# A change to a kernel

A Trainium2 kernel in raw Bass. Each change is traced through the code before it is run; then its result is given, and at the end why.

## The inputs

From the reference program:

~~~python
D_MODEL = 1024
BATCH = 1
SEQ = 256
DEPTH = 2
HEAD_DIM = 64
ATT_HEADS = D_MODEL // 128
ATT_WIDTH = ATT_HEADS * HEAD_DIM
DILATED_CONFIGS = ((128, 1), (512, 4), (2048, 16))
BLOCK = 128
ROPE_THETA = 10000.0
RWKV_HEAD = 64
RWKV_HEADS = D_MODEL // 128
RWKV_WIDTH = RWKV_HEADS * RWKV_HEAD
DECAY_LORA = 64
AAA_LORA = 64
GATE_LORA = 128
RWKV_COLS = 3 * RWKV_WIDTH + DECAY_LORA + AAA_LORA + GATE_LORA
GMLP_CHUNK = 128
GMLP_GROUPS = 8
GMLP_WIDTH = D_MODEL // 2
GMLP_GROUP_DIM = GMLP_WIDTH // GMLP_GROUPS
N_BRANCH = 3
IN_COLS = 3 * ATT_WIDTH + RWKV_COLS + 2 * GMLP_WIDTH + N_BRANCH * D_MODEL
D_FF = 2816
CONV_WIDTH = 3
RMS_EPS = 1e-6
LN_EPS = 1e-5
GN_EPS = 64e-5
N_HEADS = 8
KV_HEADS = 2
GROUP = N_HEADS // KV_HEADS
Q_DIM = N_HEADS * HEAD_DIM
KV_DIM = KV_HEADS * HEAD_DIM
WINDOW = 128
NUM_BUCKETS = 32
MAX_DISTANCE = 128
CONV_DIM = 512
CONV_WIDTH_2 = 31
N_BRANCHES = 2
GATE_DIM = N_BRANCHES * D_MODEL
PLE_DIM = 256
NEG_INF = -1e9
def setup_inputs(seed=0):
    out = dict(first_inputs(seed))
    for name, value in second_inputs(seed + 1).items():
        if name != "x":
            out[name + "_2"] = value
    return out
def setup_inputs(seed=0):
    import zlib
    import numpy as np
    out = dict(_drawn_inputs(seed))
    spreads = {}
    factors = {'norm_mix': 3.244,
     'rwkv_w_up': 8.0,
     'rwkv_a0': 8.0,
     'rwkv_k_k': 6.893,
     'rwkv_k_a': 5.451,
     'rwkv_gn_w': 8.0,
     'rwkv_gn_b': 8.0,
     'gmlp_ln_g': 8.0,
     'gmlp_ln_b': 8.0,
     'gmlp_b_s': 6.561,
     'ffn_conv_b': 8.0,
     'rel_bias_2': 8.0,
     'norm_ffn1_2': 5.476,
     'norm_mix_2': 6.201,
     'q_norm_2': 8.0,
     'k_norm_2': 8.0,
     'sink_2': 8.0,
     'conv_b_2': 12.279,
     'conv_ln_g_2': 20.535,
     'conv_ln_b_2': 20.197,
     'norm_ffn2_2': 6.141,
     'norm_pe_2': 64.0}
    for name, (base, spread) in spreads.items():
        noise = np.random.default_rng([zlib.crc32(name.encode()), seed]).standard_normal(out[name].shape)
        drawn = base * np.exp(spread * noise) if base else spread * noise
        out[name] = __import__('jax').numpy.asarray(drawn.astype(out[name].dtype))
    for name, factor in factors.items():
        out[name] = (out[name] * factor).astype(out[name].dtype)
    return out
~~~

## The kernel

This version passes the check below. Parts that the changes do not touch are left out, as marked.

~~~python
import math
from contextlib import ExitStack
import numpy as np
import concourse.bass as bass
from concourse import mybir
from concourse.alu_op_type import AluOpType as ALU
ACT = mybir.ActivationFunctionType
AX = mybir.AxisListType
F32 = mybir.dt.float32
F32R = mybir.dt.float32r
MUL, ADD, SUB, MAX, MIN = ALU.mult, ALU.add, ALU.subtract, ALU.max, ALU.min
S = 256
D = 1024
KD = 8
FF = 2816
KF = 22
L = 2
BT = 8
FIRST = 16
# ... lines 20 to 27 stand in the diff
CB = BT * 128
RAW, HL, RAWA = 7, 5, 2
U0 = 16512
KB = 1024
I_RWKV = 1536
# ... lines 33 to 37 left out
PAR2 = [("norm_ffn1_2", 8), ("norm_mix_2", 8), ("q_norm_2", 1), ("k_norm_2", 1), ("conv_w_2", 124),
# ... lines 39 to 41 left out
def par_columns():
    at, n = {}, 0
# ... lines 44 to 48 left out
        at[name, 0] = (n, w)
# ... lines 50 to 55 left out
CSTC = {}
# ... lines 57 to 91 left out
    return np.ascontiguousarray(np.concatenate([c[n] for n, _ in CST], axis=1).astype(np.float32))
# ... lines 93 to 106 left out
    return oh, np.ascontiguousarray(np.repeat(valid, 8, axis=0)), flip
class Signal:
    def __init__(self, handle, step=1):
        self.handle, self.step, self.n, self.at = handle, step, 0, {}
# ... lines 111 to 113 left out
    def then_inc(self, sig, *names, frees=None):
        sig.n += sig.step
        for name in names:
            sig.at[name] = sig.n
        if frees is not None:
            self.banks.freed[frees] = (sig, names[0])
        if self.instruction is not None:
            self.instruction.then_inc(sig.handle, sig.step)
# ... lines 122 to 126 left out
        self.last, self.turn = [None] * len(self.aps), {}
    def take(self, pool, use):
        n = self.turn[pool] = (self.turn.get(pool, -1) + 1) % len(pool)
        before, self.last[pool[n]] = self.last[pool[n]], use
        self.of[use] = pool[n]
        return before
# ... lines 133 to 137 left out
    def wait_ge(self, sig, name=None):
        if name is None:
            v = sig.n
        else:
            assert self.e is None or name in sig.at, name
            v = sig.at.get(name, 0)
        if v > self.seen.get(id(sig), 0):
            self.seen[id(sig)] = v
            if self.e is not None:
                self.e.wait_ge(sig.handle, v)
# ... lines 148 to 151 left out
    def mm(self, out, l, r, start, stop):
        return self.done(lambda e: e.matmul(out, l, r, start=start, stop=stop, skip_group_check=True))
# ... lines 154 to 156 left out
    def tt(self, out, a, b, op):
        return self.done(lambda e: e.tensor_tensor(out, a, b, op))
# ... lines 159 to 183 left out
    def act(self, out, in_, f, bias=None, scale=1.0, acc=None):
        kw = {}
        if bias is not None:
            kw["bias"] = bias
        if acc is not None:
            kw["accum_out"] = acc
        return self.done(lambda e: e.activation(out, in_, f, scale=scale, **kw))
class Flow:
# ... lines 192 to 197 left out
    def tick(self):
        for name in reversed(list(self.sides)):
            if next(self.sides[name], "end") == "end":
                del self.sides[name]
    def tiles(self, n):
        for _ in range(n):
            self.n += 1
            if self.n % BT == 0:
                self.at_block(self.n // BT - 1)
                self.tick()
    def chain(self, name, steps, step, first=False):
        g = self.steps(steps, step)
        if first:
            self.sides = {name: g, **self.sides}
        else:
            self.sides[name] = g
# ... lines 214 to 224 left out
    def finish(self, name):
# ... lines 226 to 248 left out
def rwkv_steps(l):
# ... lines 250 to 253 left out
    for c in range(2):
# ... lines 255 to 259 left out
        s += [("u1", c), "next", ("u12", c), "next", ("u2", c), "next", ("y", c), "next"]
    return s + [("centre",), "next", ("var",), "next", ("out",), ("ys1",)]
def att1_steps(l):
    return [("scores", 0), "next", ("scores", 1), ("flag", ("qk free", l)), ("max", 0), "next", ("exp", 0), ("max", 1), "next",
            ("divide", 0), ("exp", 1), "next", ("divide", 1), "next", "next", ("turn", 0), "next", ("until", ("ys free", l)), ("out", 0),
            ("turn", 1), "next", ("out", 1)]
def att2_steps(l):
    s = ["next", "next"]
    for p in range(2):
        s += [("scores", p), "next", ("max", p)] + [("out", 0)] * p
        s += ["next", ("exp", p), "next", ("divide", p), "next", "next", ("turn", p), "next"]
    return s + [("out", 1)]
# ... lines 272 to 287 stand in the diff
def main_order():
    s = []
    for l in range(L):
# ... lines 291 to 300 left out
        s += [("qk", l, p) for p in range(4)] + [("v", l), ("attention1", l)]
        s += [("branch2", l, p) for p in range(4)] + [("flag", ("ys free", l)), ("until", ("qk free", l))]
        s += [("gate", l, 1, p) for p in range(4)] + [("finish", ("att1", l))]
        s += [("branch0", l, m) for m in range(8)] + [("finish", ("rwkv", l)), ("pause if", (l, 2))]
        s += [("branch1", l, p) for p in range(4)] + [("pause", False), ("need", l, 2), ("out half", l), ("pause if", (l, 4))]
        s += [("wout", l, p) for p in range(4)] + [("need", l, 3), ("need", l, 4), ("norm2", l), ("slow", True)]
# ... lines 307 to 315 stand in the diff
        s += [("ple", l, m) for m in range(8)]
    return s
ORDER = main_order()
MAIN, WIDE, GEN, ONE, STAT = (0, 1, 3), (0, 1, 4, 5, 6, 7), (4, 5, 6, 7), (2,), (3,)
CONV, ATT2 = (4,), (5, 6, 7, 2)
# ... lines 321 to 323 left out
def build(nc, T):
    ctx = ExitStack()
    order = []
    with ctx:
        cur = [U0]
        def place(name, cols, dt=F32, at=None, parts=128):
            if at is None:
                at = cur[0]
# ... lines 332 to 351 left out
        def un(a, n):
            return ar[:, a * 256:(a + n) * 256]
        def alias(name, a, n, dt=F32R):
            return place(name, n * 256, dt, at=base + a * KB)
        def t256(ap, k):
            return ap[k] if isinstance(ap, list) else ap[:, k * 256:(k + 1) * 256]
        def t512(ap, k):
            return ap[:, k * 512:(k + 1) * 512]
        def halves(ap, n):
            return [t256(ap, 2 * k) for k in range(n)], [t256(ap, 2 * k + 1) for k in range(n)]
        def C(name):
            a, w = CSTC[name]
            return cst[:, a:a + w]
        def P(name, l=0, j=0, n=1):
            a, w = PARC[name, l]
            return par[:, a + j:a + j + n]
# ... lines 368 to 378 left out
        ps = Banks([b[:, :] for b in bank])
        statb, adab = bank[3][:, :], bank[2][:, :]
        signals = []
        def signal(name, step=1):
            signals.append(Signal(ctx.enter_context(nc.semaphore(name)), step))
            return signals[-1]
        pe_main, v_main, a_main, g_main = (signal(f"{e}_main") for e in ("pe", "dve", "act", "pool"))
        pe_rw, v_rw, a_rw, g_rw = (signal(f"{e}_rwkv") for e in ("pe", "dve", "act", "pool"))
        pe_at, v_at, a_at, g_at = (signal(f"{e}_attention") for e in ("pe", "dve", "act", "pool"))
        pe_cv, v_cv, a_cv = (signal(f"{e}_conv") for e in ("pe", "dve", "act"))
# ... lines 389 to 395 left out
        d_crow, d_par0, d_par, d_cst0, d_cst1, d_cst, d_lora, d_small, d_b2, d_scr, d_p, d_pp, d_pq, d_out = (
# ... lines 397 to 455 left out
        qk, sw = un(0, 8), un(8, 4)
# ... lines 457 to 469 left out
        oneh, relb, vmask, fb = un(97, 2), un(99, 1), un(100, 2), un(102, 2)
        flip = un(61, 1)[:, 0:128]
        ftmp2 = [un(97 + 2 * i, 2) for i in range(4)]
        gated = [un(89, 2), un(91, 2)]
        qr, sq = un(0, 5), un(6, 5)
        Vt2 = un(5, 1)
        Cb = ar[:, 11 * 256:11 * 256 + 4 * 286].rearrange("p (m t) -> p m t", m=4)
        gA, gC = un(73, 8), un(89, 8)
        rcol = sml[:, 176:178]
        S_ = un(28, 8).rearrange("p (s T k) -> p s T k", s=4, T=2)
        S8 = S_.rearrange("p s T k -> p (s T) k")
# ... lines 481 to 487 stand in the diff
        def v4(ap):
            return ap.rearrange("p (m T) -> p m T", m=4)
# ... lines 490 to 493 left out
        def tensor_program(e):
            pe = Line(e, ps)
            def take(pool, use):
                before = ps.take(pool, use)
                if before in ps.freed:
                    pe.wait_ge(*ps.freed[before])
                return ps(use)
            f = Flow(nothing, nothing)
            def tile(keys):
                b, i = divmod(f.n, BT)
                n = len(keys)
                assert i + n <= BT
                if e is None:
                    order.extend(keys)
                pe.wait_ge(v_main, ("lo", b))
                f.n += n
                cols = slice(i * 128, (i + n) * 128)
                return hi[b % HL][:, cols], lo[b % RAW][:, cols], [("block", b)] if i + n == BT else []
# ... lines 512 to 518 left out
            def start():
                pairs = Z_PAIRS[0]
                outs = [take(Z_START, ("z", 0, p)) for p in pairs]
                for k in range(KD):
                    for n, p in enumerate(pairs):
                        for j in range(2):
                            w, ends = plain_tile(("w_in", 0, k, ("c", I_RWKV + (2 * p + j) * 128)))
# ... lines 526 to 534 left out
            def proj(out, name, l, m, x, nk=KD, end=()):
                xh, xl, ready = x
                for k in range(nk):
                    wh, wl, ends = tile([(name, l, k, m)])
# ... lines 539 to 547 left out
            def pair(pool, use, name, l, cols, x, nk=KD):
# ... lines 549 to 551 left out
            def first_pairs(pool, uses, name, l, cols, x):
                xh, xl, ready = x
                outs = [take(pool, use) for use in uses]
                for k in range(KD):
                    for o, use, ms in zip(outs, uses, cols):
                        for j, m in enumerate(ms):
                            wh, wl, ends = tile([(name, l, k, m)])
# ... lines 559 to 568 left out
            def wide(name, l, x, outs, turns, nk=KD, ready=None):
                banks = {}
                for k, n in turns:
# ... lines 572 to 574 left out
                    wh, wl, ends = tile([(name, l, k, ("c", m))])
# ... lines 576 to 586 left out
            def token_rows(pools, uses, name, l, col, x, width):
                xh, xl, ready = x
                outs = [take(pool, use)[:, 0:width * 128] for pool, use in zip(pools, uses)]
                for k in range(KD):
                    wh, wl, ends = tile([(name, l, k, ("c", col + 128 * i)) for i in range(width)])
# ... lines 592 to 848 left out
            def attention2(l):
                def step(what, p):
                    if what == "scores":
                        for j in range(2):
                            o = [take(ATT2, ("s", l, p, g, j)) for g in range(2)]
                            pe.wait_ge(v_main, ("k norm", l))
                            for c in range(2):
                                for g in range(2):
                                    rows = slice(64 * g, 64 * g + 64)
                                    at = (2 * p + j) * 256 + c * 128
                                    i = pe.mm(t256(o[g], c), qr[rows, at:at + 128], qr[rows, 1024:1280], True, True)
                                    if c:
                                        i.then_inc(pe_at, ("s", l, p, g, j))
                    elif what == "turn":
                        for s in range(4):
                            o = take(ATT2, ("turn2", l, p, s))
                            pe.wait_ge(a_at, ("p2", l, p))
                            for a in range(2):
                                for c in range(2):
                                    i = pe.tp(o[:, a * 256 + c * 128:a * 256 + c * 128 + 128],
                                              S_[:, s, c, a * 128:(a + 1) * 128], C("ident"))
                            i.then_inc(pe_at, ("turn2", l, p, s))
                    elif what == "out":
                        o = take(ATT2, ("att2", l, p))
                        pe.wait_ge(a_at, ("turn2", l, p, 3))
                        pe.wait_ge(a_main, ("v2", l, 1))
                        for j in range(2):
                            for a in range(2):
                                for g in range(2):
                                    i = pe.mm(o[64 * g:64 * g + 64, j * 256:(j + 1) * 256],
                                              Vt2[:, a * 128 + 64 * g:a * 128 + 64 * g + 64], PT2[:, 2 * g + j, a, :],
                                              a == 0, a == 1)
# ... lines 881 to 899 stand in the diff
                    elif what == "var":
                        o = take(CONV, ("cvar", l))
                        pe.wait_ge(v_cv, ("csq total", l))
                        pe.mm(o[:, 0:256], C("ones"), t256(cy2, 0), True, True).then_inc(pe_cv, ("cvar", l))
# ... lines 904 to 906 left out
            def updates(kind, name, l, p, cols, x, ready, nk, together=False):
# ... lines 908 to 910 left out
                for k, j in turns:
# ... lines 912 to 914 left out
                    wh, wl, ends = tile([(name, l, k, cols[j])])
# ... lines 916 to 932 left out
            for item in ORDER:
# ... lines 934 to 995 left out
                elif what == "spatial":
                    l = q[0]
                    for c in range(2):
# ... lines 999 to 1002 left out
                        for m in range(4):
                            om = o[:, m * 128:(m + 1) * 128]
# ... lines 1005 to 1068 left out
                elif what == "f down":
                    i, l, p = q
                    updates(f"f down {i}", f"w_ffn{i}_out_2", l, p, [2 * p, 2 * p + 1], actw,
# ... lines 1072 to 1077 stand in the diff
                    if m == 0:
                        squares(("mx", l), ["sum", 6, 7])
                elif what == "rcol":
                    take(ONE, item)
                    pe.wait_ge(a_main, ("rs", ("mx", q[0])))
                    for c in range(2):
                        i = pe.mm(adab[:, c:c + 1], rs_t[0:1, c * 128:(c + 1) * 128], C("one")[0:1, 0:1], True, True)
                    i.then_inc(pe_main, item)
                elif what == "qkv":
                    l, p = q
                    pair(MAIN, item, "w_in_2", l, [("q", 2 * p), ("q", 2 * p + 1)] if p < 2 else [("c", 512)], h_in(("mx", l)))
                elif what == "v2":
                    token_rows((MAIN, MAIN), [(what, q[0], c) for c in range(2)], "w_in_2", q[0], 640, h_in(("mx", q[0])), 1)
                elif what == "qk norm":
                    l = q[0]
                    for p in range(3):
                        o = take(ATT2, (what, l, p))
                        pe.wait_ge(a_main, ("qk sq", l))
                        n = slice(p * 512, min(p * 512 + 512, 1280))
                        pe.mm(o[:, 0:n.stop - n.start], C("bom"), sq[:, n], True, True).then_inc(pe_main, (what, l, p))
                elif what == "attention2":
                    f.chain(("att2", q[0]), att2_steps(q[0]), attention2(q[0]))
# ... lines 1100 to 1113 left out
mw,
# ... lines 1115 to 1124 left out
        def vector_program(e):
# ... lines 1126 to 1130 left out
            def modulation(l, m, src):
                v.wait_ge(a_main, "c row")
                v.wait_ge(d_par0, "par0")
                at = l * 48 + m
# ... lines 1135 to 1184 left out
            def x_update(kind, l, m, o, use):
                norm, g, h, hl_ = next_norm(kind, l)
                x = t256(xT, m)
                for n, part in enumerate(o):
                    if n:
                        v.wait_ge(v_main, ("x part", norm, m))
                    last = n == len(o) - 1
# ... lines 1192 to 1422 left out
            def attention2(l):
                def step(what, p):
                    sk = P("sink_2", l, 4 * p, 4).unsqueeze(2).broadcast_to([128, 4, 2])
                    if what == "scores":
                        for j in range(2):
                            for g in range(2):
                                use = ("s", l, p, g, j)
                                v.wait_ge(pe_at, use)
                                v.wait_ge(a_main, ("bias2", 7))
                                v.stt(S_[:, 2 * g + j, :, :], ps(use).rearrange("p (T k) -> p T k", T=2), 0.125,
                                      bias2[:, 4 * g + 2 * p + j, :, :], MUL, ADD).then_inc(v_at, use, frees=use)
                    elif what == "max":
                        v.wait_ge(v_at, ("s", l, p, 1, 1))
                        v.reduce(mx2.rearrange("p (s T) -> p s T", s=4), S_, MAX).then_inc(v_at)
                        v.wait_ge(v_at)
                        v.tt(v4(mx2), v4(mx2), sk, MAX).then_inc(v_at)
                        v.wait_ge(v_at)
                        v.ts(nm2, mx2, -1.0, None, MUL).then_inc(v_at, ("max2", l, p))
                        v.wait_ge(v_at)
                        v.tt(v4(es2), v4(nm2), sk, ADD).then_inc(v_at, ("sink", l, p))
                    elif what == "divide":
                        v.wait_ge(a_at, ("exp2", l, p))
                        v.tt(rs2, rs2, es2, ADD).then_inc(v_at)
                        v.wait_ge(v_at)
                        v.recip(rs2, rs2).then_inc(v_at, ("divide2", l, p))
                    elif what == "out":
                        use = ("att2", l, p)
                        sl = slice(p * 512, (p + 1) * 512)
                        v.wait_ge(a_at, use)
                        v.tt(ysl[:, sl], ps(use), ysh[:, sl].bitcast(F32), SUB).then_inc(v_at, use, frees=use)
                return step
            def conv2(l):
                def w(m, j):
                    return P("conv_w_2", l, j * 4 + m)
                def step(what, *q):
                    if what == "taps":
                        pr, j0 = q
                        for j in range(j0, min(j0 + 2, CV)):
                            for m in (pr, pr + 1):
                                o = t256(cacc, m)
                                if j == 0:
                                    v.wait_ge(v_main, ("c", l, m))
                                    x = v.ts(o, Cb[:, m, 0:256], w(m, 0), P("conv_b_2", l, m), MUL, ADD)
                                else:
                                    v.wait_ge(v_cv, ("tap", l, m, j - 1))
                                    x = v.stt(o, Cb[:, m, j:j + 256], w(m, j), o, MUL, ADD)
                                x.then_inc(v_cv, ("tap", l, m, j))
# ... lines 1470 to 1476 stand in the diff
                            v.wait_ge(v_cv, ("conv sum", l, 2))
                            v.tt(cy2[:, 0:512], cacc[:, 0:512], cacc[:, 512:1024], ADD).then_inc(v_cv, ("conv half", l))
                            v.wait_ge(v_cv, ("conv half", l))
                            v.tt(cy2[:, 0:256], cy2[:, 0:256], cy2[:, 256:512], ADD).then_inc(v_cv, ("conv total", l))
                    elif what == "mean":
                        v.wait_ge(pe_cv, ("cmean", l))
                        v.stt(q4(cyc), bc(ps(("cmean", l))[:, 0:256], 1, [128, 4, 256]), -2.0, q4(cacc), MUL, ADD).then_inc(
                            v_cv, ("cmean", l), frees=("cmean", l))
                    elif what == "square":
                        v.wait_ge(a_cv, ("csq", l))
                        v.tt(cy2[:, 0:512], cy2[:, 0:512], cy2[:, 512:1024], ADD).then_inc(v_cv, ("csq half", l))
                        v.wait_ge(v_cv, ("csq half", l))
                        v.tt(cy2[:, 0:256], cy2[:, 0:256], cy2[:, 256:512], ADD).then_inc(v_cv, ("csq total", l))
                    elif what == "norm":
                        v.wait_ge(a_cv, ("crs", l))
                        v.tt(q4(cyc), q4(cyc), bc(cacc[:, 0:256], 1, [128, 4, 256]), MUL).then_inc(v_cv, ("cnorm", l))
                    elif what == "split":
                        for half in range(2):
                            sl = slice(half * 512, (half + 1) * 512)
                            v.wait_ge(a_cv, ("split", l, half))
                            v.tt(ycl[:, sl], cy2[:, sl], ych[:, sl].bitcast(F32), SUB).then_inc(v_cv, ("split", l, half))
                return step
            def rope(l, p):
# ... lines 1500 to 1502 left out
                v.tt(two(o), two(o), bc(C("cos"), 1, [128, 2, 256]), MUL).then_inc(v_main, ("cos", l, p))
                v.wait_ge(v_main, ("cos", l, p))
                v.wait_ge(g_main, ("sin", l, p))
                v.tt(o, o, s, ADD).then_inc(v_main, ("qk", l, p))
            def p_low(l):
                v.wait_ge(a_main, ("p", l))
                v.tt(pfl[:, :], pf, pfh[:, :].bitcast(F32), SUB).then_inc(v_main, ("p", l))
            def merge(name, l, m, h, low):
                v.wait_ge(a_main, (name, l, m))
                v.tt(t256(low, m), t256(merged, m), t256(h, m).bitcast(F32), SUB).then_inc(
# ... lines 1513 to 1524 left out
            for item in ORDER:
# ... lines 1526 to 1706 left out
                elif what == "f":
# ... lines 1708 to 1728 left out
                    if nid == ("f1", 0) and 1 <= m <= 8:
                        x = t256(xT, m - 1)
                        v.stt(x, x, P("norm_final", 0, m - 1), rs_t, MUL, MUL).then_inc(v_main, ("final x", m - 1))
# ... lines 1732 to 1736 left out
                elif what == "c" or what == "c last":
# ... lines 1738 to 1747 left out
                    m = 3 if what == "c last" else q[1] - 1
                    if m >= 0:
                        th = gated[m % 2]
                        v.wait_ge(a_main, ("c th", l, m))
                        v.wait_ge(g_main, ("Cb", l))
# ... lines 1753 to 1758 stand in the diff
                    f.tiles(8 * n)
                    o = qr[:, p * 512:p * 512 + n * 256].rearrange("p (j t) -> p j t", j=n)
# ... lines 1761 to 1764 left out
                elif what == "v2":
                    f.tiles(8)
                elif what == "qk norm":
                    l = q[0]
                    v.wait_ge(a_main, ("qk rs", l))
                    v.stt(qr[:, 0:1024], qr[:, 0:1024], P("q_norm_2", l), sq[:, 0:1024], MUL, MUL).then_inc(v_main)
                    v.stt(qr[:, 1024:1280], qr[:, 1024:1280], P("k_norm_2", l), sq[:, 1024:1280], MUL, MUL).then_inc(
                        v_main, ("k norm", l))
                elif what == "attention2":
                    f.chain(("att2", q[0]), att2_steps(q[0]), attention2(q[0]))
# ... lines 1775 to 1780 left out
                elif what == "attn out":
# ... lines 1782 to 1785 left out
                    v.wait_ge(a_main, ("gate2", l, p))
                    v.stt(merged[:, sl], gA[:, sl], 1.0, ps(item), ADD, MUL).then_inc(v_main, item, frees=item)
                elif what == "conv out":
# ... lines 1789 to 1792 left out
                    v.wait_ge(a_main, ("gate2", l, 4 + p))
                    v.stt(gc, gc, 1.0, ps(item), ADD, MUL).then_inc(v_main, ("conv out gated", l, p), frees=item)
                    mg = merged[:, p * 512:(p + 1) * 512]
                    v.wait_ge(v_main, ("conv out gated", l, p))
# ... lines 1797 to 1820 left out
        def scalar_program(e):
# ... lines 1822 to 1829 left out
            def square(norm, m):
# ... lines 1831 to 1884 left out
            def rwkv(l):
                def step(what, *q):
# ... lines 1887 to 1894 left out
                    elif what == "lora":
# ... lines 1896 to 1898 left out
                        for j in range(2):
                            m = 2 * half + j
                            a.act(t256(ld, m), t256(ps(("decay", l, half)), j), ACT.Exp, bias=negw0[:, 4 * l + m:4 * l + m + 1],
                                  scale=-1.0).then_inc(a_rw, ("exp w", l, m), frees=("decay", l, half) if j else None)
                        a.wait_ge(pe_rw, ("rate", l, half))
                        for j in range(2):
                            m = 2 * half + j
                            a.act(t256(a_, m), t256(ps(("rate", l, half)), j), ACT.Tanh, bias=halfa0[:, 4 * l + m:4 * l + m + 1],
                                  scale=0.5).then_inc(a_rw, ("rate", l, half), frees=("rate", l, half) if j else None)
# ... lines 1908 to 1923 left out
                    elif what == "middle":
                        a.wait_ge(v_rw, ("scan", l, 7))
                        a.act(elm.unsqueeze(2), Lc.rearrange("p (m c t) -> p m c t", m=4, c=2)[:, :, 1, 63:64], ACT.Exp,
                              scale=-1.0).then_inc(a_rw, ("el", l))
# ... lines 1928 to 2018 left out
            def attention1(l):
                def step(what, p):
# ... lines 2021 to 2028 left out
                    elif what == "turn":
                        for s in range(3):
                            use = ("turn", l, p, s)
                            a.wait_ge(pe_at, use)
                            a.act(PT1[:, :, 128 * s:128 * (s + 1)], by_h(ps(use), 4), ACT.Copy).then_inc(a_at, use, frees=use)
                    elif what == "out":
# ... lines 2035 to 2037 left out
                        a.act(ysh[:, p * 512:(p + 1) * 512], ps(use), ACT.Copy).then_inc(a_at, use)
                return step
            def attention2(l):
                def step(what, p):
                    if what == "exp":
                        a.wait_ge(v_at, ("sink", l, p))
                        a.act(es2, es2, ACT.Exp).then_inc(a_at)
                        a.wait_ge(v_at, ("max2", l, p))
                        for j in range(8):
                            a.act(S_[:, j // 2, j % 2, :], S_[:, j // 2, j % 2, :], ACT.Exp, bias=nm2[:, j:j + 1],
                                  acc=rs2[:, j:j + 1]).then_inc(a_at, *([("exp2", l, p)] if j == 7 else []))
                    elif what == "divide":
                        a.wait_ge(v_at, ("divide2", l, p))
                        for j in range(8):
                            a.act(S_[:, j // 2, j % 2, :], S_[:, j // 2, j % 2, :], ACT.Identity, scale=rs2[:, j:j + 1]).then_inc(
                                a_at, *([("p2", l, p)] if j == 7 else []))
                    elif what == "turn":
                        for s in range(4):
                            use = ("turn2", l, p, s)
                            a.wait_ge(pe_at, use)
                            a.act(PT2[:, s, :, :].rearrange("p a t -> p (a t)"), ps(use), ACT.Copy).then_inc(a_at, use, frees=use)
                    elif what == "out":
                        use = ("att2", l, p)
                        a.wait_ge(pe_at, use)
# ... lines 2062 to 2079 stand in the diff
                    elif what == "var":
                        vr = cacc[:, 0:256]
                        a.wait_ge(pe_cv, ("cvar", l))
                        a.act(vr, ps(("cvar", l))[:, 0:256], ACT.Ln, bias=C("eps5"), scale=2.0).then_inc(
                            a_cv, ("cvar", l), frees=("cvar", l))
                        a.wait_ge(a_cv, ("cvar", l))
                        a.act(vr, vr, ACT.Exp, scale=-0.5).then_inc(a_cv, ("crs", l))
                    elif what == "silu":
                        a.wait_ge(v_cv, ("cnorm", l))
                        for half in range(2):
                            for m in (2 * half, 2 * half + 1):
                                a.act(t256(cy2, m), t256(cyc, m), ACT.Silu, bias=P("conv_ln_b_2", l, m),
                                      scale=P("conv_ln_g_2", l, m)).then_inc(a_cv, ("conv y", l, m))
                            sl = slice(half * 512, (half + 1) * 512)
# ... lines 2094 to 2100 stand in the diff
                i, l, m = item[1:]
                if m >= 4:
                    a.wait_ge(v_main, ("act", (f"f{i}", l), m - 4))
                for j in range(2):
                    use = (*item, j)
                    a.wait_ge(pe_main, use)
                    a.act(t256(ftmp2[m % 4], j), t256(ps(use), 1), ACT.Copy).then_inc(a_main, ("share", *use))
            def ffn_halves(nid, m, x, sig_name):
                a.wait_ge(v_main, sig_name)
                a.act(t256(acth, m), x, ACT.Copy).then_inc(a_main, ("act", nid, m))
            a.wait_ge(d_crow, "c row")
            a.act(crow[0:1, :], crow[0:1, :], ACT.Silu).then_inc(a_main, "c act")
            for half in range(2):
# ... lines 2114 to 2118 left out
                a.act(crow[:, half * 512:(half + 1) * 512], ps(use), ACT.Copy, scale=1024.0).then_inc(
# ... lines 2120 to 2123 left out
            for item in ORDER:
# ... lines 2125 to 2314 left out
                elif what == "c" or what == "c last":
# ... lines 2316 to 2320 left out
                    m = 3 if what == "c last" else q[1] - 1
                    if m >= 0:
                        th = gated[m % 2][:, 0:256]
                        a.wait_ge(v_main, ("c th", l, m))
# ... lines 2325 to 2330 stand in the diff
                elif what == "qkv":
                    l, p = q
                    f.tiles(16 if p < 2 else 8)
                    if p == 2:
                        a.wait_ge(v_main, item)
                        a.act(sq, qr, ACT.Square).then_inc(a_main, ("qk sq", l))
                        a.table()
                elif what == "v2":
                    l = q[0]
                    f.tiles(8)
                    a.wait_ge(a_main, ("rcol", l))
                    for c in range(2):
                        a.wait_ge(pe_main, (what, l, c))
                        a.act(Vt2[:, c * 128:(c + 1) * 128], ps((what, l, c))[:, 0:128], ACT.Identity,
                              scale=rcol[:, c:c + 1]).then_inc(a_main, (what, l, c), frees=(what, l, c))
                elif what == "qk norm":
                    l = q[0]
                    for p in range(3):
                        use = (what, l, p)
                        n = slice(p * 512, min(p * 512 + 512, 1280))
                        a.wait_ge(pe_main, use)
                        a.act(sq[:, n], ps(use)[:, 0:n.stop - n.start], ACT.Ln, bias=C("eps6")).then_inc(a_main, use, frees=use)
                    a.wait_ge(a_main, (what, l, 2))
                    a.act(sq, sq, ACT.Exp, scale=-0.5).then_inc(a_main, ("qk rs", l))
                elif what == "attention2":
                    f.chain(("att2", q[0]), att2_steps(q[0]), attention2(q[0]), True)
                elif what == "gate2" or what == "gate2 last":
                    l = q[0]
                    if what == "gate2":
                        f.tiles(16)
                    p = 7 if what == "gate2 last" else q[1] - 1
                    if p >= 0:
                        dst = (gA if p < 4 else gC)[:, (p % 4) * 512:(p % 4 + 1) * 512]
                        a.wait_ge(v_main, ("gate2", l, p))
                        a.act(dst, dst, ACT.Tanh).then_inc(a_main, ("gate2", l, p))
                elif what == "attn out":
                    f.tiles(8)
                elif what == "conv out":
                    l, p = q
                    f.tiles(8)
                    for m in (2 * p - 2, 2 * p - 1) if p else ():
                        a.wait_ge(v_main, ("conv out", l, m // 2))
                        merge("m2", l, m, mh)
                    for m in (6, 7) if p == 3 else ():
                        a.wait_ge(v_main, ("conv out", l, 3))
# ... lines 2376 to 2390 left out
        def pool_program(e):
# ... lines 2392 to 2395 left out
            for item in ORDER:
# ... lines 2397 to 2431 left out
                elif what == "qk":
# ... lines 2433 to 2436 left out
                    g.tt(two(s), two(s), bc(C("sin"), 1, [128, 2, 256]), MUL).then_inc(g_main, ("sin", l, p))
# ... lines 2438 to 2459 left out
                elif what == "mixer2":
                    l = q[0]
                    g.wait_ge(v_main, ("x", ("mx", l), 7))
                    g.memset(Cb, 0.0).then_inc(g_main, ("Cb", l))
                elif what == "c":
# ... lines 2465 to 2470 stand in the diff
                    f.chain(("att2", q[0]), att2_steps(q[0]), nothing)
                elif what == "ple":
                    f.tiles(8)
        def sync_program(e):
# ... lines 2475 to 2503 left out
            ident, cos = CSTC["ident"][0], CSTC["cos"][0]
            s.dma(crow[0:1, :], T["crow"]).then_inc(d_crow, "c row")
            s.dma(cst[:, 0:ident], T["cst"][:, 0:ident]).then_inc(d_cst0, "cst0")
# ... lines 2507 to 2514 left out
            for item in ORDER:
# ... lines 2516 to 2588 left out
                    f.tiles(2 * KF)
                elif what == "f":
# ... lines 2591 to 2596 stand in the diff
                    f.chain(("att2", q[0]), att2_steps(q[0]), nothing)
                elif what == "f first":
                    pass
# ... lines 2600 to 2633 left out
def packed_parameters(inputs):
    cols = []
    for l in range(L):
        for name, w in PAR1 + PAR2:
# ... lines 2638 to 2643 left out
            else:
                cols.append(v.reshape(w, 128).T)
    for name, w in PARG:
        cols.append(np.asarray(inputs[name], np.float32).reshape(w, 128).T)
    return np.ascontiguousarray(np.concatenate(cols, axis=1))
def stream(inputs, order, nblk):
    out = np.zeros((nblk, 128, BT, 128), np.float32)
    for n, (name, l, k, m) in enumerate(order):
        w = inputs[name[0]][l, name[1]] if isinstance(name, tuple) else inputs[name][l]
        rows = w[k * 128:(k + 1) * 128]
        if name == "w_attn_out_2":
# ... lines 2655 to 2660 stand in the diff
            t = np.concatenate([rows[:, 64 * m[1]:64 * m[1] + 64], rows[:, 64 * (m[1] + 4):64 * (m[1] + 4) + 64]], axis=1)
        out[n // BT, :, n % BT, :] = t
    return out.reshape(nblk, 128, BT * 128)
# ... lines 2664 to 2706 left out
~~~

## The check

Each version is built for the chip and then run in the instruction-level simulator with its race detector on. The run must end, and the outputs must be finite and agree with the reference within bounds. A version can fail by a data race, a semaphore race, a deadlock, NaN or inf, wrong values, a read of memory that it has not written, or a refusal by the build. The simulator fills memory that was never written with NaN and refuses most reads of bytes that still belong to an earlier tile.

## Change 1, to the kernel above

~~~diff
--- before.py
+++ after.py
@@ -20,8 +20,9 @@
 PLAIN = 8
 SUMMED = 5
 CW, CV = 31, 20
+TW = S + CW - CV - 1
 NT1 = 58 * 8 + 24 * 4 + 64 + 44 * 8 + 22 * 8
-NT2 = 2 * (44 * 8 + 22 * 8) + 30 * 8 + 32 + 32 + 64 + 64 + 16
+NT2 = 2 * (44 * 8 + 22 * 8) + 30 * 8 + 32 + 32 + 64 + 64 + 16 + 4 * 11
 NBLK = L * (NT1 + NT2) // BT
 NABLK = L * 48
 PAR0 = 78
@@ -272,16 +273,8 @@
 def conv2_steps(l):
     s = []
     for pair in (0, 2):
-        todo = [(m, j) for m in (pair, pair + 1) for j in range(CV, CW)]
-        built = []
         for j in range(0, CV, 2):
-            s += [("taps", pair, j)]
-            if j >= 4:
-                s += [("pe tap", pair, *t) for t in built.pop(0)]
-            built.append(todo[:3])
-            del todo[:3]
-            s += [("diag", pair, *t) for t in built[-1]] + ["next"]
-        assert not any(built), built
+            s += [("taps", pair, j), "next"]
         s += [("conv sum", pair)]
     return s + ["next", ("mean",), "next", ("square",), "next", ("var",), "next", ("norm",), ("silu",), "next", ("split",)]
 LN_STEPS = [("stats",), "next", ("sqrt",), "next", ("recip",), "next", ("norm",)]
@@ -307,9 +300,11 @@
         s += [("up first", l)] + [("up", l, m) for m in range(KF + 2)] + [("down", l, p) for p in range(4)]
     for l in range(L):
         s += [("f first", 1, l)] + [("f", 1, l, m) for m in range(KF + 2)] + [("f down", 1, l, p) for p in range(4)]
-        s += [("mixer2", l), ("c", l, 0), ("c", l, 1), ("c", l, 2), ("conv2", l), ("c", l, 3), ("c last", l), ("rcol", l)]
-        s += [("qkv", l, p) for p in range(3)] + [("v2", l), ("qk norm", l), ("attention2", l)]
-        s += [("gate2", l, p) for p in range(8)] + [("gate2 last", l), ("finish", ("att2", l))]
+        s += [("mixer2", l), ("c", l, 0), ("c", l, 1), ("c", l, 2), ("conv2", l), ("tap halves", l, (0, 1)), ("c", l, 3),
+              ("c last", l), ("rcol", l), ("taps", l, 0)]
+        s += [("qkv", l, p) for p in range(3)] + [("tap halves", l, (2, 3)), ("v2", l), ("qk norm", l), ("attention2", l)]
+        s += [("gate2", l, 0), ("gate2", l, 1), ("taps", l, 2)] + [("gate2", l, p) for p in range(2, 8)]
+        s += [("gate2 last", l), ("finish", ("att2", l))]
         s += [("attn out", l, p) for p in range(4)] + [("finish", ("conv2", l))]
         s += [("conv out", l, p) for p in range(4)] + [("wo", l, p) for p in range(4)]
         s += [("f first", 2, l)] + [("f", 2, l, m) for m in range(KF + 2)] + [("f down", 2, l, p) for p in range(4)]
@@ -481,7 +476,7 @@
         PT2 = un(36, 8).rearrange("p (s a t) -> p s a t", s=4, a=2)
         mx2, nm2, rs2, es2 = sml[:, 144:152], sml[:, 152:160], sml[:, 160:168], sml[:, 168:176]
         cacc, cyc, cy2 = un(16, 4), un(20, 4), un(24, 4)
-        diag = [un(61, 4)[:, i * 128:(i + 1) * 128] for i in range(8)]
+        Ch, Cl = ([alias(name, at, 4)[:, i * TW:(i + 1) * TW] for i in range(3)] for name, at in (("Ch", 20), ("Cl", 24)))
         pf, pfh, pfl = un(49, 2), alias("pfh", 51, 2), alias("pfl", 57, 2)
         pp, ppq = [un(73, 8), un(97, 8)], un(81, 8)
         ptmp = [un(99, 1), un(100, 1)]
@@ -881,19 +876,8 @@
                         i.then_inc(pe_at, ("att2", l, p))
                 return step
             def conv2(l):
-                taps = [0]
                 def step(what, *q):
-                    if what == "pe tap":
-                        pr, m, j = q
-                        if (m, j) == (pr, CV):
-                            take(CONV, ("conv", l, pr))
-                        d = diag[taps[0] % 8]
-                        taps[0] += 1
-                        pe.wait_ge(a_cv, ("diag", l, m, j))
-                        pe.wait_ge(v_main, ("c", l, m))
-                        pe.mm(t256(ps(("conv", l, pr)), m - pr), d, Cb[:, m, j:j + 256], j == CV, j == CW - 1).then_inc(
-                            pe_cv, ("tap", l, m, j))
-                    elif what == "mean":
+                    if what == "mean":
                         o = take(CONV, ("cmean", l))
                         pe.wait_ge(v_cv, ("conv total", l))
                         pe.mm(o[:, 0:256], C("ones"), t256(cy2, 0), True, True).then_inc(pe_cv, ("cmean", l))
@@ -1072,6 +1056,23 @@
                             lambda k: pe.wait_ge(v_main, ("act", (f"f{i}", l), k)), KF)
                 elif what == "conv2":
                     f.chain(item, conv2_steps(q[0]), conv2(q[0]))
+                elif what == "taps":
+                    l, pr = q
+                    o = take(CONV, ("conv", l, pr))
+                    for m in (pr, pr + 1):
+                        pe.wait_ge(v_cv, ("tap halves", l, m))
+                        for j in range(CV, CW):
+                            wh, wl, ends = tile([("conv_w_2", l, j, ("diag", m))])
+                            om = t256(o, m - pr)
+                            ch, cl = (x[m % 3][:, j - CV:j - CV + 256] for x in (Ch, Cl))
+                            pe.mm(om, wl, ch, j == CV, False)
+                            pe.mm(om, wh, ch, False, False)
+                            i = pe.mm(om, wh, cl, False, j == CW - 1)
+                            names = ends + ([("conv", l, pr)] if (m, j) == (pr + 1, CW - 1) else [])
+                            if names:
+                                i.then_inc(pe_main, *names)
+                            if ends:
+                                f.tick()
                 elif what == "c":
                     l, m = q
                     pair((MAIN[0:2], (5,), MAIN, MAIN)[m], item, "w_in_2", l, [("c", 1280 + m * 128), ("c", 768 + m * 128)], h_in(("mx", l)))
@@ -1470,7 +1471,7 @@
                     elif what == "conv sum":
                         pr = q[0]
                         o = cacc[:, pr * 256:(pr + 2) * 256]
-                        v.wait_ge(pe_cv, ("tap", l, pr + 1, CW - 1))
+                        v.wait_ge(pe_main, ("conv", l, pr))
                         v.wait_ge(v_cv, ("tap", l, pr + 1, CV - 1))
                         v.tt(o, o, ps(("conv", l, pr)), ADD).then_inc(v_cv, ("conv sum", l, pr), frees=("conv", l, pr))
                         if pr == 2:
@@ -1753,6 +1754,13 @@
                         v.stt(Cb[:, m, 15:271], th[:, 0:256], 1.0, th[:, 256:512], ADD, MUL).then_inc(v_main, ("c", l, m))
                 elif what == "conv2":
                     f.chain(item, conv2_steps(q[0]), conv2(q[0]))
+                elif what == "tap halves":
+                    l = q[0]
+                    for m in q[1]:
+                        v.wait_ge(a_cv, ("tap high", l, m))
+                        v.tt(Cl[m % 3], Cb[:, m, CV:CV + TW], Ch[m % 3].bitcast(F32), SUB).then_inc(v_cv, ("tap halves", l, m))
+                elif what == "taps":
+                    f.tiles(2 * (CW - CV))
                 elif what == "qkv":
                     l, p = q
                     n = 2 if p < 2 else 1
@@ -2062,18 +2070,8 @@
                         a.act(ysh[:, p * 512:(p + 1) * 512], ps(use), ACT.Copy).then_inc(a_at, use)
                 return step
             def conv2(l):
-                built = [0]
                 def step(what, *q):
-                    if what == "diag":
-                        pr, m, j = q
-                        n = built[0]
-                        built[0] += 1
-                        if n >= 8:
-                            a.wait_ge(pe_cv, ("tap", l, *conv_taps[n - 8]))
-                        a.wait_ge(d_cst1, "cst1")
-                        a.act(diag[n % 8], C("ident"), ACT.Identity, scale=P("conv_w_2", l, j * 4 + m)).then_inc(
-                            a_cv, ("diag", l, m, j))
-                    elif what == "square":
+                    if what == "square":
                         a.wait_ge(v_cv, ("cmean", l))
                         a.act(cy2, cyc, ACT.Square).then_inc(a_cv, ("csq", l))
                         a.table()
@@ -2094,7 +2092,6 @@
                             a.wait_ge(a_cv, ("conv y", l, 2 * half + 1))
                             a.act(ych[:, sl], cy2[:, sl], ACT.Copy).then_inc(a_cv, ("split", l, half))
                 return step
-            conv_taps = [(m, j) for pr in (0, 2) for m in (pr, pr + 1) for j in range(CV, CW)]
             def merge(name, l, m, h):
                 a.act(t256(h, m), t256(merged, m), ACT.Copy).then_inc(a_main, (name, l, m))
             def ffn_shares(item):
@@ -2325,6 +2322,15 @@
                         a.act(th, th, ACT.Tanh).then_inc(a_main, ("c th", l, m))
                 elif what == "conv2":
                     f.chain(item, conv2_steps(q[0]), conv2(q[0]))
+                elif what == "tap halves":
+                    l = q[0]
+                    for m in q[1]:
+                        a.wait_ge(v_main, ("c", l, m))
+                        if m == 3:
+                            a.wait_ge(pe_main, ("conv", l, 0))
+                        a.act(Ch[m % 3], Cb[:, m, CV:CV + TW], ACT.Copy).then_inc(a_cv, ("tap high", l, m))
+                elif what == "taps":
+                    f.tiles(2 * (CW - CV))
                 elif what == "rcol":
                     a.wait_ge(pe_main, item)
                     a.act(rcol, adab[:, 0:2], ACT.Copy).then_inc(a_main, item, frees=item)
@@ -2465,6 +2471,8 @@
                     f.tiles(16)
                 elif what == "conv2":
                     f.chain(item, conv2_steps(q[0]), nothing)
+                elif what == "taps":
+                    f.tiles(2 * (CW - CV))
                 elif what == "qkv":
                     f.tiles(16 if q[1] < 2 else 8)
                 elif what == "attention2":
@@ -2591,6 +2599,8 @@
                     f.tiles(16 if 2 <= q[2] < KF else 0)
                 elif what == "conv2":
                     f.chain(item, conv2_steps(q[0]), nothing)
+                elif what == "taps":
+                    f.tiles(2 * (CW - CV))
                 elif what == "qkv":
                     f.tiles(16 if q[1] < 2 else 8)
                 elif what == "attention2":
@@ -2655,6 +2665,8 @@
             rows = np.concatenate([w[64 * k:64 * k + 64], w[64 * (k + 4):64 * (k + 4) + 64]])
         if isinstance(m, int):
             t = rows[:, m * 128:(m + 1) * 128]
+        elif m[0] == "diag":
+            t = np.diag(w[k, m[1] * 128:(m[1] + 1) * 128])
         elif m[0] == "c":
             t = rows[:, m[1]:m[1] + 128]
         else:
~~~

### Trace

1. The diff, hunk by hunk.
 - Constants: `TW` is new. `NT2` grows by 44 tiles, and through it `NBLK`.
 - `conv2_steps`: "diag" and "pe tap" go; V taps and "conv sum" stay.
 - `main_order`: adds `("tap halves", l, (0,1))`, `("taps", l, 0)`, `("tap halves", l, (2,3))`, `("taps", l, 2)`.
 - Buffers: `diag` in units 61-64 goes; F32R slots `Ch` (units 20-23) and `Cl` (24-27) come, over `cyc` and `cy2`.
 - PE: taps run in the main order from streamed diagonal tiles, into the CONV bank 4.
 - V: "conv sum" waits on `pe_main`; new "tap halves" and "taps".
 - ACT: diagonal builds go; `Ch` copies come.
 - Pool and sync count tiles; `stream` builds the diagonals.

2. Sizes. TW = 256+31-20-1 = 266. `Cb[:, m, 20:286]` ends exactly at the 286-column row. The matmul slice for j=20 is 0:256, for j=25 is 5:261, for j=30 is 10:266. Three slots take 798 of 1024 columns. Nothing runs over.

3. Tile count. Each `taps` has 2*(31-20) = 22 tiles, so 44 a layer, which equals 4*11. NT1 = 464+96+64+352+176 = 1152. NT2 was 1056+240+32+32+64+64+16 = 1504 and becomes 1548. L*(1152+1548) = 5400, which divided by 8 is 675, an integer. All four side programs add `f.tiles(22)`.

4. Does misalignment break `assert i + n <= BT`? In layer 0 the offset is 6 after the first taps and 12 mod 8 = 4 after the second; layer 1 starts at 4, goes to 2, then to 0. Multi-key tiles come only from `token_rows`, and `v2` calls it with width 1. Every other second-half item shown takes one key, so n=1 always fits. Block ends now fall inside items, which `tile` reports through `ends`; a `f down` of 44 tiles already leaves offset 4 after it. The bodies that attach `ends` in `pair` and `token_rows` are left out.

5. Producers of the halves. `("c", l, m)` is written by V at item `c` m+1, so m=0 and 1 exist after `("c", l, 2)`, where the first "tap halves" stands; m=2 and 3 exist after "c last", before the second. ACT waits `v_main ("c", l, m)`, copies into `Ch`, and increments `("tap high", l, m)`. V waits for that and writes `Cl`, then increments `("tap halves", l, m)`. PE waits for it before the first matmul of m, which covers `Ch` through V's own wait. Both halves are written before the read.

6. Slot reuse. m=0,1,2,3 use slots 0,1,2,0. Can m=3 overwrite m=0 too early? ACT does `a.wait_ge(pe_main, ("conv", l, 0))` when m is 3. That name is attached at (m,j) = (1,30), the last matmul of pair 0, and the Trainium skill states on its TensorE page that matmuls complete in program order. V writes `Cl[0]` only after ACT's increment. The overwrite is ordered.

7. Overlap with `cyc` and `cy2`. V first writes `cy2` at "conv sum" 2, after `pe_main ("conv", l, 2)`, hence after every `Cl` read. `cyc` is written at "mean", after `pe_cv ("cmean", l)`, later still. Layer 1 writes `Ch` after ("c", 1, m), far behind layer 0's silu and split, and V's chain carries that order. The first half's tenants of units 20-27 are in lines left out. Earlier PE reads there would be ordered by the `c` matmuls on which V waited. The mixer's normalised halves are still read by `gate2`, when the old code already wrote `cy2`, so they do not lie there.

8. PSUM. `take(CONV, ("conv", l, 0))` takes bank 4; c3 uses MAIN (0,1,3), c1 uses bank 5, att2 uses 5,6,7,2. The group for m=pr starts at j=20 with the wl product and stops at wh*cl, j=30. The group for m=pr+1 starts later in the same bank. Per the Trainium skill's PSUM page, its first matmul clears bits and not data; group one is finished, so its 256 columns survive. Then V adds all 512 columns.

9. Could the second `take` of bank 4 hang? It waits for V's "conv sum" 0, in chain segment 11. In layer 0, V's tiles after `conv2` add up to 16, 38, 78, 86, 102 and 118 by `gate2` 1, so segment 11 comes at tile 88, inside `gate2` 0, before `taps` 2. In layer 1, at offset 4, tick 11 comes at tile 84, inside `v2`. PE has issued pair 0's taps well before either. Segment 21 comes at 168 or 164 tiles, beyond the 140 at which `taps` 2 ends. PE's "mean" in segment 22 therefore takes bank 4 after ("conv", l, 2). No cycle appears.

10. ACT blocking on `("conv", l, 0)` at the second "tap halves": ACT has by then counted tiles through `qkv` 2, beyond those that PE needs for pair 0. V is past the same items too. PE's weights are supplied, so the wait resolves.

11. `Cb` clearing in layer 1: Pool waits `v_main ("x", ("mx", 1), 7)`. The readers of `Cb` are now V and ACT only; V waited for each ACT copy, so V's later increment covers both.

12. Removed waits. ACT loses `d_cst1` with its read of `ident`; `pe_cv` waits for taps go with the diagonals. "var" still reads `C("eps5")`, whose column is in lines left out; no printed line makes it depend on `cst1`.

13. Values. `P("conv_w_2", l, j*4+m)` under `v.reshape(w, 128).T` matches an array [31,512], and `np.diag(w[k, m*128:(m+1)*128])` with k=j takes the same 128 weights. `rows` is an empty slice and unused. A diagonal is its own transpose, so its use as stationary is right. wl*ch + wh*ch + wh*cl drops only low times low. Whether hidden packing scales `conv_w_2` cannot be read from the printed lines.

14. Operands. `Ch` and `Cl` are F32R like the `alias` default; ACT and V write them from F32 and V reads `Ch` by `bitcast(F32)`, the form used for `ysh`. One doubt: `alias(name, at, 4)` sits inside `for i in range(3)`, so each name is placed three times at one address. `place` is mostly left out and nothing printed rejects that; the bytes are the same for each call.

15. Forecast. The riskiest new access is the write of `Ch[0]` for m=3 over m=0, closed by ACT's wait on `("conv", l, 0)`. What remains is the repeated alias name, a possible refusal by the build, and a possible hidden weight scale. No printed line turns either into a fault, so the version should pass.

Verdict before the run: it passes the check (chance of passing: 77 in 100).

### Result

The version deadlocked.

~~~text
DeadlockException: Deadlock detected!
simulate(): machine quiescent with 61 timeline(s) still parked — deadlock:
  core 0 I-10439: parked on SemWait { wait: SyncWait { sync_type: semaphore, id: 101, ant_name: Some("dve_main"), wait_mode: sem_ge_imm, wait_value: Some(1091), wait_reg: None }, receive_overhead_ns: 29 }
  core 0 I-10
~~~

## Trying a fix

The message, which is cut, shows an instruction parked on `dve_main` for 1091. Its engine and that increment's name cannot be recounted from printed lines. A wait for `("lo", b)` is likely, since PE makes one in every `tile`. Each new `taps` item has 2*(31-20) = 22 tiles, set by `range(CV, CW)` under `CV` = 20. Old second-half items, with the four `f down` items taken together, filled whole blocks. After the change layer 0 leaves the mixer at offset 4, so later fixed runs touch one block more: 32 tiles touch five blocks instead of four. Side programs prepare later blocks only at whole-block counts, so a run that just fitted likely waits for `lo` that V makes later. A repair needs whole blocks per `taps`. Twelve PE taps give 24 tiles, without padding or left-out lines.

~~~diff
--- before.py
+++ after.py
@@ -20,8 +20,8 @@
 PLAIN = 8
 SUMMED = 5
-CW, CV = 31, 20
+CW, CV = 31, 19
 TW = S + CW - CV - 1
 NT1 = 58 * 8 + 24 * 4 + 64 + 44 * 8 + 22 * 8
-NT2 = 2 * (44 * 8 + 22 * 8) + 30 * 8 + 32 + 32 + 64 + 64 + 16 + 4 * 11
+NT2 = 2 * (44 * 8 + 22 * 8) + 30 * 8 + 32 + 32 + 64 + 64 + 16 + 4 * (CW - CV)
 NBLK = L * (NT1 + NT2) // BT
 NABLK = L * 48
~~~

Every `taps` item now ends on a block boundary: 24 tiles each, 48 a layer, and 676 blocks in all. `TW` is 267, so three slots take 801 of 1024 columns, and `Cb[:, m, 19:286]` ends at its row. V keeps ten tap segments; the last holds tap 18 alone. "conv sum" 0 comes at tile 88, before `taps` 2 starts at 120. The main risk is that left-out lines hold another cause of the deadlock, or a fault behind it. Chance of passing: 62 in 100.

The patched version passed the check.

The run confirms only that this layout passes; the patched version was not run on a chip. The cause guessed at left-out lines, and "A repair needs whole blocks per `taps`" is false: alignment is no condition. The patch removes the deadlock by starting the attention chain one tick later against conv2 in layer 0, and moves tap 19 of each channel group from V to PE. The opposite chain orders stay; dropping the `True` in ACT's `attention2` chain would make ACT's order V's.

## Why change 1 failed

The cycle sits in layer 0. From `("conv2", l)` to `("attention2", l)` stand 16+22+40+8 = 86 tiles, so ten ticks pass first. Counting segments from 0, tick 25 runs conv2 segment 24, `("norm",), ("silu",)`, with attention segment 14, `("out", 1)`.

`tick` walks `reversed(list(self.sides))`. V takes attention first: its wait on `a_at` for ("att2", 0, 1) precedes its conv norm. ACT chained attention with `True`, so its wait for ("cnorm", 0) precedes the copy that increments ("att2", 0, 1). Each waits for an increment queued behind the other's wait; the Trainium skill makes both queues strict FIFO.

Before the change 64 tiles, eight ticks, put segment 24 opposite 16, past attention's end. Layer 1 of the failing version, at offset 4, has 13 there, where V's attention does nothing. The patch's 88 tiles, eleven ticks, give 13 in both layers. A chip would hang on the failing version too, since these waits can never be met; not run there.

The trace in hindsight. Step 9 went wrong with "No cycle appears". Its tile counts are right, but they were used only for bank 4 and PE. No step compared the order of the two side chains within one tick on ACT and V, and `f.chain(("att2", q[0]), att2_steps(q[0]), attention2(q[0]), True)` was never quoted.

The printed code was enough: `{name: g, **self.sides}` together with `reversed` gives ACT the opposite order to V, and step 9's own 86 tiles fix which segments meet.

Step 10 closed only ACT's wait on `("conv", l, 0)`, which does resolve. The repeated alias names doubted in step 14 stand in the patched version as well, so the build accepts them; the hidden weight scale of step 13 is no fault under this check either. Step 15 named only those two doubts as what remained, so its "the version should pass" rested on step 9's false conclusion.

To carry over. When a change moves tiles between the starts of two side chains, or segments within one of them, recount which segments share a tick in each layer, and check that engines that run the chains in opposite orders do not wait on each other within that tick.
